# A change to a kernel

A Trainium2 kernel in raw Bass. Each change is traced through the code before it is run; then its result is given, and at the end why.

## The inputs

From the reference program:

~~~python
D_MODEL = 1024
BATCH = 1
SEQ = 256
DEPTH = 2
CHUNK = 64
N_A = DEPTH // 2
N_B = DEPTH - N_A
N_DENSE = (DEPTH + 1) // 2
N_MOE = DEPTH // 2
GMLP_CHUNK = 128
A_FFN = 6 * D_MODEL
A_HALF = A_FFN // 2
A_GROUPS = 8
A_GROUP_DIM = A_HALF // A_GROUPS
B_HEAD_DIM = 64
B_HEADS = D_MODEL // B_HEAD_DIM
Q_BLOCK = 128
D_FF = ((8 * D_MODEL // 3 + 255) // 256) * 256
N_EXPERTS = 8
TOP_K = 2
D_EXPERT = 7 * D_MODEL // 2
RMS_EPS = 1e-6
NEG_INF = -1e30
HEAD_DIM = 64
ROT_DIM = HEAD_DIM // 4
ROPE_THETA = 500000.0
DIL_GROUPS = ((128, 1), (512, 4), (2048, 16))
HEADS_PER_DIL_GROUP = 2
N_HEADS_A = len(DIL_GROUPS) * HEADS_PER_DIL_GROUP
N_HEADS_B = 6
N_HEADS_M = 4
MOBA_BLOCK = 256
MOBA_TOPK = 3
MOBA_Q_CHUNK = 32
N_MEM = 256
D_FF_2 = 4 * D_MODEL
N_BRANCH = 3
WIDTH_A = N_HEADS_A * HEAD_DIM
WIDTH_A_OUT = HEADS_PER_DIL_GROUP * HEAD_DIM
WIDTH_B = N_HEADS_B * HEAD_DIM
WIDTH_M = N_HEADS_M * HEAD_DIM
D_IN = 3 * WIDTH_A + 3 * WIDTH_B + WIDTH_M + N_BRANCH * D_MODEL
def setup_inputs(seed=0):
    out = dict(first_inputs(seed))
    for name, value in second_inputs(seed + 1).items():
        if name != "x":
            out[name + "_2"] = value
    return out
def setup_inputs(seed=0):
    import zlib
    import numpy as np
    out = dict(_drawn_inputs(seed))
    spreads = {}
    factors = {'a_v_norm_g': 3.173,
     'kv_norm_g': 8.0,
     'kv_b_f': 3.658,
     'k_norm_g': 3.925,
     'b_norm_g': 4.478,
     'q_norm_g': 8.0,
     'norm_mix_2': 3.945,
     'norm_mem_2': 8.0}
    for name, (base, spread) in spreads.items():
        noise = np.random.default_rng([zlib.crc32(name.encode()), seed]).standard_normal(out[name].shape)
        drawn = base * np.exp(spread * noise) if base else spread * noise
        out[name] = jnp.asarray(drawn.astype(out[name].dtype))
    for name, factor in factors.items():
        out[name] = (out[name] * factor).astype(out[name].dtype)
    return out
~~~

## The kernel

This version passes the check below. Parts that the changes do not touch are left out, as marked.

~~~python
from contextlib import ExitStack
import concourse.bass as bass
from concourse import mybir
F32 = mybir.dt.float32
F32R = mybir.dt.float32r
BF16 = mybir.dt.bfloat16
I32 = mybir.dt.int32
U32 = mybir.dt.uint32
ALU = mybir.AluOpType
ACT = mybir.ActivationFunctionType
AX = mybir.AxisListType
P = 128
S = 256
NT = S // P
D = 1024
KC = D // P
BANK = 512
# ... lines 18 to 20 left out
A_HALF = 3072
A_GROUPS = 8
# ... lines 23 to 26 left out
HEADS = D // HD
# ... lines 28 to 39 left out
ROT = 8
UNIT = 2048
RING = 3
AHEAD = RING - 1
E_RAW = 7
C_ID, C_TRI, C_IOTA, C_ONES, C_COS = 0, 128, 256, 384, 640
N_MASK = 6
C_SIN = C_COS + NT * ROT
N_CST = C_SIN + NT * ROT
G_A, G_F, G_KV, G_B, G_BT = 0, 8, 16, 24, 32
G_M = 40
G_K, G_Q, G_BF, G_L = 48, 49, 50, 51
N_SML = G_L + DEPTH * 3 * KC
GATES = [0, 1, 4, 5, 2, 3]
QKVG = [("kv", 0), ("kv", 1), ("bi", 0), ("bi", 1), ("kv", 2), ("kv", 3), ("bi", 2), ("bi", 3)]
def unit_numbers():
    first, layer = [], []
    two = lambda *k: [(*k, 0), (*k, 1)]
    for c in range(NA):
        first += two("av", c)
# ... lines 60 to 87 left out
T_FIRST = ([("nA", g) for g in range(4)] + [("wsT", i) for i in range(2)] + [("sp", j) for j in range(2 * A_GROUPS)]
# ... lines 89 to 97 left out
NOT_SPLIT = ("wsT", "sp", "fT", "kT", "qT", "qT2", "kT2")
# ... lines 99 to 116 left out
PROJ = {k: n for n, k in enumerate([("av", c) for c in range(NA)] + QKVG + [("in", c) for c in range(NQ)] + [("mk", 0)]
# ... lines 118 to 121 left out
NORMS = {k: n for n, k in enumerate(["A", "V", "F", "KV", "K", "Q", "M", "X", "Mem", "U"])}
LATE = {k: n for n, k in enumerate(["A", "F", "KV", "M", "X", "Mem", "U"])}
XRS = {k: n for n, k in enumerate(["O0", "O", "M", "Y0", "Y"])}
H_STAGE = {k: n for n, k in enumerate(["A", "F", "B", "X", "U"])}
# ... lines 126 to 138 left out
CAUSAL, NEAR, D4, D4OFF, D16, D16OFF = range(N_MASK)
# ... lines 140 to 172 left out
def program(nc, x, mem, cst_d, masks_d, sml_d, gv_d, gm_d, gfin_d, a_w_spatial, kv_f, m_w_router, w_first, w_expert,
            w_layer, out):
    ctx = ExitStack()
    with ctx:
        def sb(name, shape, dt=F32):
            return ctx.enter_context(nc.sbuf_tensor(name, shape, dt))
        def sem(name):
            return ctx.enter_context(nc.semaphore(name))
# ... lines 181 to 185 left out
        x_hi = sb("x_hi", [P, KC, S], F32R)
        x_lo = sb("x_lo", [P, KC, S], F32R)
        t_hi = sb("t_hi", [P, KC, S], F32R)
        t_lo = sb("t_lo", [P, KC, S], F32R)
        gu = sb("gu", [P, NT, BANK])
        pr = sb("pr", [P, NT, BANK])
        arena = sb("arena", [P, 6 * NT * D])
        qz = sb("qz", [P, HEADS, S])
        kT = sb("kT", [P, KC, S])
        cst = sb("cst", [P, N_CST])
        sml = sb("sml", [P, N_SML])
        identb = sb("identb", [P, P], BF16)
        maskb = sb("maskb", [P, N_MASK, P], BF16)
# ... lines 199 to 203 left out
        sd = sb("sd", [P, 2 * HEADS])
        rs = sb("rs", [P, 2 * HEADS])
        rsn = sb("rsn", [P, len(LATE), NT])
        ssv = sb("ssv", [P, NT, NA])
        nmx = sb("nmx", [P, 2, 8])
        sums = sb("sums", [P, NT, HEADS])
        rsum = sb("rsum", [P, NT, HEADS])
        npass_i = sb("npass_i", [P, 1], I32)
        ident = cst[:, C_ID:C_ID + P]
        tri = cst[:, C_TRI:C_TRI + P]
        iota = cst[:, C_IOTA:C_IOTA + P]
# ... lines 215 to 221 stand in the diff
        gv_b = slab(3, A_HALF)
        wsT = slab(4, A_GROUPS * P, at=D).rearrange("p (g i) -> p g i", g=A_GROUPS)
        ws = slab(5, A_GROUPS * P).rearrange("p (g j) -> p g j", g=A_GROUPS)
        wsr = slab(5).rearrange("p (t g i) -> p t g i", t=NT, g=A_GROUPS)
        k_t = slab(0).rearrange("p (t n) -> p t n", t=NT)
        v_t = slab(1).rearrange("p (t n) -> p t n", t=NT)
        q_t = slab(2).rearrange("p (t n) -> p t n", t=NT)
        gate_t = slab(3).rearrange("p (t n) -> p t n", t=NT)
        sq_t = slab(4).rearrange("p (t n) -> p t n", t=NT)
        sel = slab(5).rearrange("p (h j) -> p h j", h=HEADS)
        fz = sq_t[:, 0, 0:S]
        fa = sq_t[:, 0, S:2 * S]
        fe = sq_t[:, 0, 2 * S:3 * S]
        ncum = sq_t[:, 1, 0:S]
        diag = pr[:, :, 0:P]
# ... lines 237 to 239 left out
        comb = slab(0, S, at=D + 512)
# ... lines 241 to 257 left out
        rot = pr[:, :, :].rearrange("p t n -> p (t n)")[:, 0:768].rearrange("p (f g h r) -> p f g h r", f=4, g=2, h=12)
        gfin = slab(0, D)
        Y = ctx.enter_context(nc.psum_tensor("Y", [P, 4, BANK], F32))
        U = ctx.enter_context(nc.psum_tensor("U", [P, 2, BANK], F32))
# ... lines 262 to 264 left out
        p_sb = gu[:, :, :].rearrange("p a n -> p (a n)")
        pT_sb = pr[:, :, :].rearrange("p a n -> p (a n)")
        def pair(n):
            return [U[:, t, :] for t in range(NT)] if n % 2 == 0 else [Y[:, t, :] for t in range(NT)]
        side = [Y[:, NT + t, :] for t in range(NT)]
        def branch_banks(br):
            return {0: [Y[:, 0, :], Y[:, 1, :]], 2: [U[:, 0, :], U[:, 1, :]], 1: [Y[:, 2, :], Y[:, 3, :]]}[br]
        def tokens(e):
            return slice(e % 2 * SLOTS, (e % 2 + 1) * SLOTS)
        def hid_banks(key):
            return pair(1 if key[1] == 1 else 0)
# ... lines 276 to 282 stand in the diff
        s_wf = sem("s_wf")
        s_wr = sem("s_wr")
        s_gm = sem("s_gm")
        s_mem = sem("s_mem")
        s_gfin = sem("s_gfin")
        s_zero = sem("s_zero")
        s_bf = sem("s_bf")
        loaded = [sem(f"loaded{i}") for i in range(RING)]
        hi_ready = sem("hi_ready")
# ... lines 292 to 294 left out
        t_split = sem("t_split")
        t_done = sem("t_done")
# ... lines 297 to 359 left out
        def filled(key, l=None):
            n = T_NUM[key] + 1
            return n if l is None else l * N_TL + n
# ... lines 363 to 383 left out
        def layer_gain(l, j):
            at = G_L + (l * 3 + j) * KC
            return sml[:, at:at + KC]
# ... lines 387 to 397 left out
        def o0_no(l=None):
            return 2 if l is None else 2 + 2 * l + 2
        def o_no(t, l=None):
            return t + 1 if l is None else l * NT + NT + t + 1
        def unit_slot(u):
            return u % RING
        def e_raw(k):
            i = k % E_RAW
# ... lines 406 to 415 stand in the diff
            sp.wait_ge(xr_ready, xr_no("O"))
            sp.sem_inc(e_lo, E_RAW)
            npass = sp.alloc_register("npass")
            with sp.Fori(0, npass) as ps:
                base = sp.snap(ps * N_EU)
                for k in range(N_EU):
                    if k == E_RAW - RING:
                        sp.wait_ge(lo_ready, N_FIRST)
                    sp.wait_ge(e_lo, base + (k + 1))
                    sp.dma_start(e_raw(k), w_expert[k]).then_inc(e_loaded[k % E_RAW], 16)
                sp.wait_ge(r_done, 1)
                sp.reg_load(npass, npass_i[0:1, 0:1])
            passes = sp.value_load(npass_i[0:1, 0:1], min_val=1, max_val=2)
            units = sp.snap(passes * N_EU + E_RAW)
            sp.wait_ge(e_lo, units)
            for l in range(DEPTH):
                for u in range(N_FIRST, N_FIRST + N_LAYER):
                    if u == N_FIRST + RING:
                        sp.wait_ge(h_done, h_no("X", 1, l))
                        sp.dma_start(memr, mem.rearrange("b (t p) d -> p (b t) d", p=P)).then_inc(s_mem, 16)
                    sp.wait_ge(lo_ready, l * N_LAYER + (u + 1 - RING))
                    sp.dma_start(raw[:, unit_slot(u), :], w_layer[l, u - N_FIRST]).then_inc(loaded[unit_slot(u)], 16)
            for t in range(NT):
                sp.wait_ge(xr_ready, xr_no("M") + DEPTH * 2 + t + 1)
                sp.dma_start(out[0, t * P:(t + 1) * P, :], xr[:, t, :]).then_inc(s_out, 16)
# ... lines 441 to 449 stand in the diff
            pool.wait_ge(xr_ready, xr_no("O"))
            pool.dma_start(gm_b, gm_d.partition_broadcast(P)).then_inc(s_gm, 16)
            pool.wait_ge(o_done, o_no(1, DEPTH - 1))
            pool.dma_start(gfin, gfin_d.partition_broadcast(P)).then_inc(s_gfin, 16)
        @block.scalar
        def _(act):
            at = [0]
            def hi(u, l=None):
                s = unit_slot(u)
                n = LANDED[u]
                act.wait_ge(loaded[s], n if l is None else l * (N_LAYER // RING * 16) + n)
                if u >= RING:
                    n = u + 1 - RING
                    act.wait_ge(unit_used, n if l is None else l * N_LAYER + n)
                act.activation(w_hi[:, s, :], raw[:, s, :], ACT.Copy).then_inc(hi_ready, 1)
            def ahead(key, l=None):
                end = N_FIRST if l is None else N_FIRST + N_LAYER
                while at[0] < min(UNITS[key] + AHEAD + 1, end):
                    hi(at[0], l)
                    at[0] += 1
            def root(key, n, l=None):
                act.wait_ge(n_var, norm_no(key, l))
                act.activation(sd[:, 0:n], var[:, 0:n], ACT.Sqrt).then_inc(n_sd, 1)
                if key in LATE:
                    act.wait_ge(rs_ready, rs_no(key, l))
            def split_rows(name, dest, gain, l=None, groups=4, start=0):
                for g in range(start, groups):
                    act.wait_ge(t_filled, filled((name, g), l))
                    b = T_BANK[name, g]
                    t, k0, tok = token_tile(g)
                    if gain is None:
                        last = act.activation(dest[:, k0:k0 + 4, tok], T[:, b, :].rearrange("p (k n) -> p k n", k=4), ACT.Copy)
                    else:
                        for i in range(4):
                            last = act.activation(dest[:, k0 + i, tok], T[:, b, i * P:(i + 1) * P], ACT.Copy,
# ... lines 485 to 492 left out
            def gains(c):
                return sml[:, c:c + KC]
# ... lines 495 to 500 left out
            def hidden(key, func, norm, l=None, width=BANK):
# ... lines 502 to 506 left out
                for t in range(NT):
                    last = act.activation(gu[:, t, 0:width], hid_banks(key)[t][:, 0:width], func, scale=late(norm, t))
# ... lines 509 to 523 left out
            def split_hidden(key, chunks, l=None):
                buf = key[1] % 2
                for b in range(chunks // 2):
                    k = (*key, b) if chunks == 4 else key
                    act.wait_ge(t_filled, filled(k, l))
                    d = t_hi[:, 4 * buf + 2 * b:4 * buf + 2 * b + 2, :]
                    act.activation(d.rearrange("p k n -> p (k n)"), T[:, T_BANK[k], :], ACT.Copy).then_inc(t_split, 1)
            def split_o0(dest, chunks, l=None):
                act.wait_ge(o0_turned, 1 if l is None else l + 2)
                for g in range(2):
                    k = slice(4 * g, min(4 * g + 4, chunks))
                    n = k.stop - k.start
                    act.activation(dest[:, k, 0:P], Y[:, g, 0:n * P].rearrange("p (k n) -> p k n", k=n),
                                   ACT.Copy).then_inc(o0_hi, 1)
            def softmax(items, beside, l=None):
                beside(-1)
                for i in range(-1, len(items)):
# ... lines 541 to 543 left out
                    if i + 1 == len(items):
                        split_o0(*((x_hi, KC) if l is None else (t_hi, 6)), l)
# ... lines 546 to 548 left out
                    act.wait_ge(mx_ready, item_no(i + 1, l))
                    at_col = 0
                    for j, (o, tiles) in enumerate(outs):
                        w = len(tiles) * P
                        last = act.activation(p_sb[:, at_col:at_col + w], logit_bank[:, at_col:at_col + w], ACT.Exp,
                                              bias=nmx[:, (i + 1) % 2, j:j + 1], accum_out=sums[:, t, o:o + 1])
                        at_col += w
                    last.then_inc(p_ready, 1)
            def pT_copy(i, l):
# ... lines 558 to 566 stand in the diff
            for c in range(NA):
                evac(("av", c), lambda t: v_a[:, t, c * BANK:(c + 1) * BANK], ACT.Gelu, pair(c), "A")
            root("V", NT)
            def spatial():
                for j in range(1, NT * A_GROUPS, 2):
                    t, g = j // A_GROUPS, j % A_GROUPS
# ... lines 573 to 578 stand in the diff
            mlp("fu", "fd", NF, 2, 1, ACT.Silu, "F")
            split_moved("nKV", x_hi, gains(G_KV), ("fd", NF - 2), ("fd", NF - 1), ("kv", 0, 0))
            root("KV", NT)
            def evac_part(key, banks):
                name, c = key
                dest = {"kv": (k_t, v_t), "bi": (q_t, gate_t)}[name][c // 2]
                evac(key, lambda t: dest[:, t, c % 2 * BANK:(c % 2 + 1) * BANK],
                     ACT.Sigmoid if name == "bi" and c >= 2 else ACT.Copy, banks, "KV")
            evac_part(QKVG[0], pair(0))
# ... lines 588 to 590 left out
            evac_part(QKVG[1], pair(1))
            ahead(("bi", 0, 0))
            root("K", 2 * HEADS)
            for n in range(2, 4):
                evac_part(QKVG[n], pair(n))
# ... lines 596 to 616 left out
            split_rows("oT", x_hi, None, start=2)
            split_moved("nM", x_hi, gains(G_M), ("bo", 2), ("bo", 3), ("bo", 3))
# ... lines 619 to 623 left out
            def gather_hi(e, b, n):
                act.wait_ge(e_gath, n)
                act.activation(x_hi[:, 4 * b:4 * b + 4, tokens(e)], Y[:, 3 - b, :].rearrange("p (k n) -> p k n", k=4),
                               ACT.Copy).then_inc(e_ghi, 1)
            def output():
                for n in range(2):
                    last = act.activation(ye[:, n * BANK:(n + 1) * BANK], Y[:, n, :], ACT.Copy)
                last.then_inc(e_y, 1)
            npass = act.alloc_register("npass")
            with act.Fori(0, npass) as ps:
# ... lines 634 to 638 left out
                def e_hi_next():
# ... lines 640 to 643 left out
                    act.activation(w_hi[:, s, :], e_raw(k), ACT.Copy).then_inc(e_hi, 1)
# ... lines 645 to 654 left out
                for g in range(N_STEP):
# ... lines 656 to 664 left out
                    act.activation(gu[:, 0, :], U[:, 0, :], ACT.Silu).then_inc(e_silu, 1)
# ... lines 666 to 668 left out
                    act.activation(t_hi[:, 4 * (g % 2):4 * (g % 2) + 4, 0:SLOTS],
                                   T[:, g % 2, :].rearrange("p (k n) -> p k n", k=4), ACT.Copy).then_inc(e_thi, 1)
# ... lines 671 to 678 left out
            for l in range(DEPTH):
                at[0] = max(at[0], N_FIRST) if l == 0 else at[0] - N_LAYER
                while at[0] < N_FIRST + AHEAD - 1:
                    hi(at[0], l)
                    at[0] += 1
                split_rows("nX", x_hi, layer_gain(l, 0), l, groups=2)
                while at[0] < N_FIRST + AHEAD:
                    hi(at[0], l)
                    at[0] += 1
                split_rows("nX", x_hi, layer_gain(l, 0), l, start=2)
                ahead(("in", 0, 0), l)
                root("X", NT, l)
                for c in range(NQ):
                    evac(("in", c), lambda t: qkv[:, t, c * BANK:(c + 1) * BANK], ACT.Copy, pair(c), "X", l)
# ... lines 693 to 696 left out
                evac(("mk", 0), lambda t: km[:, t, :], ACT.Copy, pair(NQ), "Mem", l)
# ... lines 698 to 712 left out
                act.wait_ge(t_filled, filled(("oT2", 2), l))
                act.activation(t_hi[:, 0:4, P:S], T[:, 0, :].rearrange("p (k n) -> p k n", k=4), ACT.Copy).then_inc(t_split, 1)
                act.wait_ge(t_filled, filled(("oT2", 3), l))
                act.activation(t_hi[:, 4:6, P:S], T[:, 1, 0:S].rearrange("p (k n) -> p k n", k=2), ACT.Copy).then_inc(t_split, 1)
                evac_gate(NG - 1)
                ahead(("pj", 1), l)
                split_rows("yT", x_hi, None, l, groups=2)
                ahead(("pj", 2), l)
                split_rows("yT", x_hi, None, l, start=2)
                split_moved("nU", x_hi, layer_gain(l, 2), ("wo", 2), ("wo", 3), ("mu", 0, 0), l)
                root("U", NT, l)
                mlp("mu", "md", NU, 4, 2, ACT.Relu, "U", l)
                ahead(("md", NU - 1, 1), l)
            for t in range(NT):
                act.wait_ge(n_var, norm_no("X") + DEPTH * 3 + t)
                act.activation(sd[:, t:t + 1], var[:, t:t + 1], ACT.Sqrt).then_inc(n_sd, 1)
        @block.vector
        def _(dve):
# ... lines 731 to 736 left out
            def lo(u, l=None):
                s = unit_slot(u)
                dve.wait_ge(hi_ready, u + 1 if l is None else l * N_LAYER + (u + 1))
                dve.tensor_tensor(w_lo[:, s, :], raw[:, s, :], w_hi[:, s, :].bitcast(F32), ALU.subtract).then_inc(lo_ready, 1)
            def ahead(key, l=None):
                end = N_FIRST if l is None else N_FIRST + N_LAYER
                while at[0] < min(UNITS[key] + AHEAD + 1, end):
                    lo(at[0], l)
# ... lines 745 to 758 left out
            def refine(n, dest, start=0):
                c = slice(start, start + n)
                order(dve.reciprocal(rs[:, c], sd[:, c]))
                order(dve.tensor_tensor(sd[:, c], rs[:, c], rs[:, c], ALU.mult))
                order(dve.tensor_tensor(sd[:, c], sd[:, c], var[:, c], ALU.mult))
                order(dve.tensor_scalar(sd[:, c], sd[:, c], -0.5, 1.5, ALU.mult, ALU.add))
                return dve.tensor_tensor(dest, rs[:, c], sd[:, c], ALU.mult)
            def split_rows(name, hi_d, lo_d, gain, l=None, groups=4, start=0):
                for g in range(start, groups):
# ... lines 768 to 778 left out
                    last.then_inc(t_done, 1)
# ... lines 780 to 786 left out
            def gains(c):
                return sml[:, c:c + KC]
            def gated(key, other, l=None):
                if key != ("au", 0):
                    ahead((*key, 1), l)
                if key[1] > 0:
                    before = (key[0], key[1] - 1)
                    dve.wait_ge(t_filled, filled((*before, 1) if key[0] != "fu" else before, l))
                dve.wait_ge(hid_act, hid(key, l))
                for t in range(NT):
                    if key[0] == "fu":
                        last = dve.scalar_tensor_tensor(pr[:, t, 0:256], hid_banks(key)[t][:, 256:512], late("F", t),
                                                        gu[:, t, 0:256], ALU.mult, ALU.mult)
                    else:
                        last = dve.tensor_tensor(pr[:, t, :], gu[:, t, :], other(key[1], t), ALU.mult)
# ... lines 802 to 813 left out
            def split_hidden(key, chunks, l=None):
                buf = key[1] % 2
                for b in range(chunks // 2):
# ... lines 817 to 819 left out
                    dve.tensor_tensor(t_lo[:, sl, :].rearrange("p k n -> p (k n)"), T[:, T_BANK[k], :],
                                      t_hi[:, sl, :].rearrange("p k n -> p (k n)").bitcast(F32),
                                      ALU.subtract).then_inc(t_done, 1)
            def add_and_split(before, key, after, name, gain, l=None):
# ... lines 824 to 826 left out
                split_rows(name, x_hi, x_lo, gain, l, groups=2)
# ... lines 828 to 830 left out
                split_rows(name, x_hi, x_lo, gain, l, start=2)
# ... lines 832 to 839 left out
            def softmax(items, beside, finish, l=None):
                for i in range(-1, len(items)):
                    if i >= 0:
                        n = sum(len(o[1]) for o in items[i][1]) * P
                        dve.wait_ge(p_turned, item_no(i, l))
                        dve.tensor_copy(pT_sb[:, BANK:n], U[:, 1, 0:n - BANK]).then_inc(pT_v, 1)
# ... lines 846 to 851 left out
                                          AX.X, ALU.max, negate=True).then_inc(mx_ready, 1)
                    beside(i)
                    if i + 1 == len(items):
                        split_o0(*((x_hi, x_lo, KC) if l is None else (t_hi, t_lo, 6)), l)
                    if i >= 0 and (i + 1 == len(items) or items[i + 1][0] != items[i][0]):
                        dve.wait_ge(pv_done, item_no(i, l))
                        finish(items[i][0])
            def over_sums(t, n):
                order(dve.reciprocal(rsum[:, t, 0:n], sums[:, t, 0:n]))
# ... lines 861 to 881 stand in the diff
                                        T[:, T_BANK["wsT", i], :]).then_inc(t_done, 1)
                    dve.wait_ge(t_done, filled(("wsT", 1)))
                    dve.memset(wsT[HD:P, :, 0:HD], 0.0)
                dve.wait_ge(proj_out, proj(("av", c)))
                for t in range(NT):
                    vs = v_a[:, t, c * BANK:(c + 1) * BANK]
                    last = dve.scalar_tensor_tensor(pr[:, t, :], vs, 1.0, vs, ALU.mult, ALU.mult,
                                                    accum_out=ssv[:, t, c:c + 1])
                order(last)
                if c == 0:
                    dve.wait_ge(s_gv, 16)
# ... lines 893 to 898 stand in the diff
            for t in range(NT):
                dve.tensor_scalar(wsr[:, t, :, :].rearrange("p g i -> p (g i)"), wsT[:, :, :].rearrange("p g i -> p (g i)"),
                                  rs[:, t:t + 1], None, ALU.mult).then_inc(v_ready, 1)
            ahead(("au", 0, 1))
            for j in range(0, NT * A_GROUPS, 2):
                t, g = j // A_GROUPS, j % A_GROUPS
                dve.wait_ge(t_filled, filled(("sp", j)))
                dve.tensor_scalar(v_a[:, t, g * A_GD:(g + 1) * A_GD], T[:, T_BANK["sp", j], 0:A_GD],
                                  sml[:, G_BT + g:G_BT + g + 1], None, ALU.add).then_inc(sp_v, 1)
            dve.wait_ge(sp_v, A_GROUPS * NT // 2)
            dve.wait_ge(sp_a, A_GROUPS * NT // 2)
            dve.sem_inc(t_done, NT * A_GROUPS)
# ... lines 911 to 920 left out
            for t in range(NT):
                last = dve.tensor_scalar(diag[:, t, :], ident, late("KV", t), None, ALU.mult)
            last.then_inc(f_diag, 1)
            dve.tensor_copy(sel, ident[:, 0:HEADS].unsqueeze(2).to_broadcast([P, HEADS, P]))
# ... lines 925 to 943 left out
            split_rows("nB", t_hi, t_lo, gains(G_B), groups=2)
            ahead(("kv", 1, 0))
            split_rows("nB", t_hi, t_lo, gains(G_B), start=2)
# ... lines 947 to 953 left out
            dve.wait_ge(t_filled, filled(("fT", 0)))
            order(dve.tensor_copy(fe[0:HEADS, :], T[0:HEADS, 0, S:2 * S]))
            dve.tensor_tensor(fz[0:HEADS, :], T[0:HEADS, 0, 0:S], fe[0:HEADS, :], ALU.mult).then_inc(t_done, 1)
            dve.wait_ge(t_done, filled(("fT", 0)))
            order(dve.tensor_scalar(fz[0:HEADS, :], fz[0:HEADS, :], sml[0:HEADS, G_BF:G_BF + 1], None, ALU.add))
# ... lines 959 to 963 left out
            for g in range(4):
                dve.wait_ge(t_filled, filled(("kT", g)))
                dve.tensor_scalar(kT[:, 2 * g:2 * g + 2, :].rearrange("p k n -> p (k n)"), T[:, T_BANK["kT", g], :],
                                  sml[:, G_K:G_K + 1], None, ALU.mult).then_inc(t_done, 1)
# ... lines 968 to 972 left out
            for g in range(4):
                dve.wait_ge(t_filled, filled(("qT", g)))
                for half in range(2):
                    r = slice(half * HD, (half + 1) * HD)
                    last = dve.tensor_scalar(qz[r, 4 * g + half:4 * g + 4:2, :],
                                             T[r, T_BANK["qT", g], :].rearrange("p (k n) -> p k n", k=2),
                                             sml[r, G_Q:G_Q + 1], HD ** -0.5, ALU.mult, ALU.mult)
                last.then_inc(t_done, 1)
# ... lines 981 to 998 left out
            split_rows("oT", x_hi, x_lo, None, start=2)
# ... lines 1000 to 1008 left out
            order(dve.tensor_copy(lg, U[:, :, N_EXP:2 * N_EXP]))
            order(dve.tensor_tensor(lg, U[:, :, 0:N_EXP], lg, ALU.add))
# ... lines 1011 to 1040 left out
            order(dve.scalar_tensor_tensor(place[:, :, 0:N_EXP], U[:, :, 16:16 + N_EXP], 1.0, chosen, ALU.add, ALU.mult))
            dve.tensor_scalar(place[:, :, 0:N_EXP], place[:, :, 0:N_EXP], -1.0, None, ALU.add)
            order(dve.tensor_reduce(most[:, 0:1], U[:, 0, 32:32 + N_EXP], AX.X, ALU.max))
# ... lines 1044 to 1053 left out
            def gather_lo(e, b, n):
                dve.wait_ge(e_ghi, n)
                dve.tensor_tensor(x_lo[:, 4 * b:4 * b + 4, tokens(e)], Y[:, 3 - b, :].rearrange("p (k n) -> p k n", k=4),
                                  x_hi[:, 4 * b:4 * b + 4, tokens(e)].bitcast(F32), ALU.subtract).then_inc(e_glo, 1)
# ... lines 1058 to 1062 left out
            with dve.Fori(0, npass) as ps:
# ... lines 1064 to 1083 left out
                for g in range(N_STEP):
# ... lines 1085 to 1087 left out
                    dve.tensor_tensor(pr[:, 0, :], gu[:, 0, :], U[:, 1, :], ALU.mult).then_inc(e_hid, 1)
# ... lines 1089 to 1092 left out
                    dve.tensor_tensor(t_lo[:, sl, 0:SLOTS], T[:, g % 2, :].rearrange("p (k n) -> p k n", k=4),
# ... lines 1094 to 1097 left out
                    if s == 3:
                        dve.wait_ge(e_turn, n0 + (e + 1))
                        dve.tensor_copy(comb, Y[:, 2, 0:S]).then_inc(e_comb, 1)
# ... lines 1101 to 1107 left out
            for l in range(DEPTH):
                at[0] = max(at[0], N_FIRST) if l == 0 else at[0] - N_LAYER
                def lo_until(u):
                    while at[0] < u:
                        lo(at[0], l)
# ... lines 1113 to 1118 left out
                split_rows("nX", x_hi, x_lo, layer_gain(l, 0), l, groups=2)
# ... lines 1120 to 1124 left out
                split_rows("nX", x_hi, x_lo, layer_gain(l, 0), l, start=2)
# ... lines 1126 to 1155 left out
                for g in range(4):
                    dve.wait_ge(t_filled, filled(("qT2", g), l))
# ... lines 1158 to 1162 left out
                    last.then_inc(t_done, 1)
                ahead_gate(1)
                for g in range(4):
                    dve.wait_ge(t_filled, filled(("kT2", g), l))
                    dve.tensor_copy(kT[:, 2 * g:2 * g + 2, :].rearrange("p k n -> p (k n)"),
                                    T[:, T_BANK["kT2", g], :]).then_inc(t_done, 1)
# ... lines 1169 to 1172 left out
                for g, n in ((2, 4), (3, 2)):
                    dve.wait_ge(t_split, split(("oT2", g), l))
                    k = slice(4 * (g - 2), 4 * (g - 2) + n)
                    dve.tensor_tensor(t_lo[:, k, P:S], T[:, g % 2, 0:n * P].rearrange("p (k n) -> p k n", k=n),
                                      t_hi[:, k, P:S].bitcast(F32), ALU.subtract).then_inc(t_done, 1)
# ... lines 1178 to 1210 left out
                after_h("U", l)
                row_scale(h, "U", l)
                mlp("mu", "md", NU, 4, 2, lambda c, t: gu[:, t, :], l)
# ... lines 1214 to 1230 left out
        def _(pe):
# ... lines 1232 to 1240 left out
            def up_moved(key, banks, name, rows, ready, l=None):
                for t, hf in ((0, 0), (0, 1), (1, 0), (1, 1)):
                    if (t, hf) == (0, 1):
                        ready(1)
                        turn_rows(name, rows, l, start=2)
                    pe.wait_ge(lo_ready, used((*key, hf), l))
                    pe.wait_ge(t_done, filled((name, 2 * t + hf), l))
                    last = up_tile(key, hf, t, banks, x_hi, x_lo)
                    if t == 1:
                        last.then_inc(unit_used, 1)
            def turn_first(name, rows, ready, l=None):
                ready(0)
                turn_rows(name, rows, l, groups=2)
# ... lines 1254 to 1307 left out
            def out_moved(key, turned, rows, ready, between, l=None, beside_first=False):
                part = lambda i: (x_hi[:, 2 * i:2 * i + 2, :], x_lo[:, 2 * i:2 * i + 2, :])
                for t, i in ((0, 0), (0, 1), (1, 0), (1, 1)):
                    if (t, i) == (0, 1):
                        ready(1)
                        turn_rows(turned, rows, l, start=2)
                    if t == 0:
                        pe.wait_ge(lo_ready, used((key, i), l))
                    if t == 1 or not beside_first:
                        pe.wait_ge(t_done, filled((turned, 2 * t), l))
# ... lines 1318 to 1320 left out
                pe.wait_ge(t_done, filled((turned, 3), l))
                down_last_two([(key, 2), (key, 3)], [part(2), part(3)], between, l)
            def fill(key, l=None):
                prev = T_PREV[key]
                if prev is not None:
                    pe.wait_ge(t_done, filled(prev, l))
                return T[:, T_BANK[key], :]
            def turn_rows(name, rows, l=None, groups=4, start=0):
                for g in range(start, groups):
                    bank = fill((name, g), l)
                    t, k0, tok = token_tile(g)
                    for i in range(4):
                        c = (k0 + i) * P
                        last = pe.transpose(bank[:, i * P:(i + 1) * P], rows[:, t, c:c + P], ident)
                    last.then_inc(t_filled, 1)
            def turn_hidden(key, chunks, l=None):
                pe.wait_ge(hid_ready, hid(key, l))
                for b in range(chunks // 2):
                    k = (*key, b) if chunks == 4 else key
                    bank = fill(k, l)
                    for i in range(2):
                        for t in range(NT):
                            c = (2 * b + i) * P
                            last = pe.transpose(bank[:, i * S + t * P:i * S + (t + 1) * P], pr[:, t, c:c + P], ident)
                    last.then_inc(t_filled, 1)
            def project(key, n, a_hi, a_lo, l=None):
                if n >= 2:
                    pe.wait_ge(proj_out, proj(key, l) - 2)
                up(key, pair(n), a_hi, a_lo, l)
            def mlp(name, dname, n_chunks, chunks, per, between, l=None, moved=None):
                def downs(c, units):
                    last_fill = (name, c, chunks // 2 - 1) if chunks == 4 else (name, c)
                    pe.wait_ge(t_done, filled(last_fill, l))
                    for i in units:
                        sl = slice(4 * (c % 2) + 2 * i, 4 * (c % 2) + 2 * i + 2)
                        key = (dname, c, i) if per == 2 else (dname, c)
                        down(key, t_hi[:, sl, :], t_lo[:, sl, :], c == 0 and i == 0, False, l)
                for c in range(n_chunks):
                    banks = hid_banks((name, c))
                    if c == 0 and moved is not None:
                        up_moved((name, 0), banks, *moved, l)
                    else:
                        if c >= 2:
                            pe.wait_ge(hid_ready, hid((name, 0 if c == 2 else c - 1), l))
                        up((name, c), banks, x_hi, x_lo, l)
# ... lines 1366 to 1376 left out
                pe.wait_ge(t_done, filled((name, c, 1) if chunks == 4 else (name, c), l))
                k0 = [4 * (m % 2) + 2 * i for m, i in last_two]
                down_last_two([(dname, m, i) if per == 2 else (dname, m) for m, i in last_two],
                              [(t_hi[:, k:k + 2, :], t_lo[:, k:k + 2, :]) for k in k0], between, l)
            def spatial():
                for j in range(NT * A_GROUPS):
                    t, g = j // A_GROUPS, j % A_GROUPS
                    pe.wait_ge(v_ready, t + 1)
                    if j < 2:
                        bank = fill(("sp", j))
                    else:
                        pe.wait_ge((sp_v, sp_a)[j % 2], j // 2)
                        bank = T[:, T_BANK["sp", j], :]
                    pe.matmul(bank[:, 0:A_GD], wsr[:, t, g, :], v_a[:, t, g * A_GD:(g + 1) * A_GD], start=True, stop=True)\
                        .then_inc(t_filled, 1)
            def turn_o0(chunks, l=None):
                pe.wait_ge(*((xr_ready, xr_no("O0")) if l is None else (o_done, o_no(0, l))))
                for c in range(chunks):
                    last = pe.transpose(Y[:, c // 4, c % 4 * P:(c % 4 + 1) * P], xr[:, 0, c * P:(c + 1) * P], ident)
                last.then_inc(o0_turned, 1)
            def softmax(items, value, beside, l=None):
                def logits(i):
# ... lines 1399 to 1401 left out
                    for o, tiles in items[i][1]:
                        for head, kp, kt, v, mask, forget in tiles:
# ... lines 1404 to 1409 left out
                            if mask is not None:
                                last = pe.matmul(dst, identb[:, :], maskb[:, mask, :], start=False, stop=True)
# ... lines 1412 to 1415 left out
                for i in range(len(items)):
# ... lines 1417 to 1419 left out
                    for j in range(n):
                        last = pe.transpose(U[:, j // 4, j % 4 * P:(j % 4 + 1) * P], p_sb[:, j * P:(j + 1) * P], ident)
# ... lines 1422 to 1427 left out
                    pe.wait_ge(pT_a, item_no(i, l))
                    pe.wait_ge(pT_v, item_no(i, l))
                    if i >= 1 and items[i - 1][0] != t:
                        pe.wait_ge(o_done, o_no(t - 1, l))
                    j = 0
                    for o, tiles in outs:
                        for m, tile in enumerate(tiles):
                            last = pe.matmul(o_bank[:, o * HD:(o + 1) * HD], pT_sb[:, j * P:(j + 1) * P], value(tile),
# ... lines 1436 to 1448 stand in the diff
                        for q in range(4):
                            last = pe.transpose(bank[:, q * P:(q + 1) * P], ws[:, 4 * i + q, :], ident)
                        last.then_inc(t_filled, 1)
            pe.wait_ge(proj_out, proj(("av", NA - 1)))
            mlp("au", "ad", NA, 4, 2, lambda: turn_first("nF", h, h_tile("A")))
            mlp("fu", "fd", NF, 2, 1, lambda: turn_first("nKV", h, h_tile("F")), moved=("nF", h, h_tile("A")))
            for n in range(4):
                if n == 0:
                    up_moved(QKVG[0], pair(0), "nKV", h, h_tile("F"))
                else:
                    if n == 2:
                        pe.wait_ge(t_done, filled(("nB", 3)))
                    if n >= 2:
                        pe.wait_ge(proj_out, proj(QKVG[n]) - 2)
                    for hf in range(2):
                        up_unit(QKVG[n], hf, pair(n), *((x_hi, x_lo) if QKVG[n][0] == "kv" else (t_hi, t_lo)))
                        if n == 1 and hf == 0:
                            turn_rows("nB", h, start=2)
                if n == 0:
                    turn_rows("nB", h, groups=2)
            pe.wait_ge(s_wf, 16)
            bank = fill(("fT", 0))
            for n, part in enumerate((x_hi, x_lo)):
                for kc in range(KC):
# ... lines 1473 to 1478 stand in the diff
            def turn_heads(name, rows):
                for g in range(4):
                    bank = fill((name, g))
                    for i in range(2):
                        for t in range(NT):
                            c = (2 * g + i) * P
                            last = pe.transpose(bank[:, i * S + t * P:i * S + (t + 1) * P], rows[:, t, c:c + P], ident)
                    last.then_inc(t_filled, 1)
            for hf in range(2):
                beside_unit(("kv", 2), hf, True, x_hi, x_lo)
            pe.wait_ge(v_ready, NT + 1)
            turn_heads("kT", k_t)
            beside_unit(("kv", 3), 0, False, x_hi, x_lo)
            pe.wait_ge(v_ready, NT + 2)
            turn_heads("qT", q_t)
            beside_unit(("kv", 3), 1, False, x_hi, x_lo)
            pe.wait_ge(t_done, filled(("qT", 3)))
            pe.wait_ge(proj_out, proj(("bi", 1)))
            pe.wait_ge(ncum_ready, 1)
            pe.wait_ge(s_bf, 2)
            def beside1(i):
                for n in BESIDE1[i + 1]:
                    u, t = n // NT, n % NT
                    beside_half(("bi", 2 + u // 2), u % 2, t, t_hi, t_lo, signal=bi_tile0 if n == 6 else None)
# ... lines 1503 to 1505 left out
            out_moved("bo", "oT", xr, o_tile, lambda: turn_first("nM", h, h_tile("B")), beside_first=True)
            pe.wait_ge(r_wr, 1)
            for t in range(NT):
                if t == 1:
                    h_tile("B")(1)
                    turn_rows("nM", h, start=2)
                pe.wait_ge(t_done, filled(("nM", 2 * t + 1)))
                for n, part in enumerate((x_hi, x_lo)):
                    for kc in range(KC):
                        last = pe.matmul(U[:, t, 0:2 * N_EXP], part[:, kc, t * P:(t + 1) * P], wr2[:, kc, :],
# ... lines 1516 to 1518 left out
            pe.matmul(U[:, 0, 16:16 + N_EXP], tri, chosen[:, 0, :], start=True, stop=True)
            pe.matmul(U[:, 1, 16:16 + N_EXP], ones, chosen[:, 0, :], start=True, stop=False)
            pe.matmul(U[:, 1, 16:16 + N_EXP], tri, chosen[:, 1, :], start=False, stop=True)
            pe.matmul(U[:, 0, 32:32 + N_EXP], ones, chosen[:, 0, :], start=True, stop=False)
            pe.matmul(U[:, 0, 32:32 + N_EXP], ones, chosen[:, 1, :], start=False, stop=True).then_inc(r_place, 1)
# ... lines 1524 to 1537 left out
            with pe.Fori(0, npass) as ps:
# ... lines 1539 to 1546 left out
                def e_up(g):
# ... lines 1548 to 1552 left out
                    for j in range(4):
# ... lines 1554 to 1556 left out
                        for q in range(4):
                            kc = 4 * (j % 2) + q
                            w = slice(q * BANK, (q + 1) * BANK)
                            last = products(U[:, j // 2, :], x_hi[:, kc, tok], x_lo[:, kc, tok], w_hi[:, r, w], w_lo[:, r, w],
                                            kc == 0, kc == KC - 1)
                        last.then_inc(e_used, 1)
                def e_down(g, units):
# ... lines 1564 to 1567 left out
                    for i in units:
# ... lines 1569 to 1571 left out
                        for q in range(2):
                            c = 4 * (g % 2) + 2 * i + q
                            for n in range(2):
                                w = slice(q * D + n * BANK, q * D + (n + 1) * BANK)
                                last = products(Y[:, n, :], t_hi[:, c, 0:SLOTS], t_lo[:, c, 0:SLOTS], w_hi[:, r, w], w_lo[:, r, w],
                                                s == 0 and i == 0 and q == 0, s == NS - 1 and i == 1 and q == 1)
                        last.then_inc(e_used, 1)
                for g in range(N_STEP):
# ... lines 1580 to 1590 left out
                    if s == 3:
                        pe.wait_ge(e_add, scat0 + (e * E_SCAT + 4))
                        for t in range(NT):
                            last = pe.transpose(Y[:, 2, t * P:(t + 1) * P], dispg[:, t, :], ident)
# ... lines 1595 to 1600 left out
                    for q in range(4):
                        last = pe.transpose(T[:, g % 2, q * P:(q + 1) * P], pr[:, 0, q * P:(q + 1) * P], ident)
# ... lines 1603 to 1614 left out
            for l in range(DEPTH):
                if l == 0:
                    turn_first("nX", h, h_tile("X", l), l)
                for c in range(NQ):
                    if c == 0:
                        up_moved(("in", 0), pair(0), "nX", h, h_tile("X", l), l)
                    else:
                        project(("in", c), c, x_hi, x_lo, l)
                    if c in (1, 2):
                        pe.wait_ge(s_mem, l * 16 + 16)
                        turn_rows("nMem", memr, l, groups=2 * c, start=2 * c - 2)
                pe.wait_ge(t_done, filled(("nMem", 3), l))
                project(("mk", 0), NQ, t_hi, t_lo, l)
                def gates(b):
                    key, hf = gate_unit(b)
                    beside_unit(key, hf, b == 0, x_hi, x_lo, l)
                def gates_half(n):
                    key, hf = gate_unit(n // NT)
                    beside_half(key, hf, n % NT, x_hi, x_lo, l)
# ... lines 1634 to 1642 left out
                for name, cols in (("qT2", q_at), ("kT2", k_at)):
                    for g in range(4):
                        bank = fill((name, g), l)
                        for i in range(2):
                            rows, c = cols[2 * g + i]
                            for t in range(NT):
                                last = pe.transpose(bank[:, i * S + t * P:i * S + (t + 1) * P], rows[:, t, c:c + P], ident)
                        last.then_inc(t_filled, 1)
                    gates(1 if name == "qT2" else 2)
                pe.wait_ge(t_done, filled(("kT2", 3), l))
# ... lines 1653 to 1659 left out
                for g, n in ((2, 4), (3, 2)):
                    bank = fill(("oT2", g), l)
                    for i in range(n):
                        c = (4 * (g - 2) + i) * P
                        last = pe.transpose(bank[:, i * P:(i + 1) * P], xr[:, 1, c:c + P], ident)
# ... lines 1665 to 1667 left out
                def branch_part(kc, t):
# ... lines 1669 to 1677 left out
                    for n in range(2):
                        w = slice(q * D + n * BANK, q * D + (n + 1) * BANK)
                        last = products(branch_banks(br)[n], t_hi[:, kc, tok], t_lo[:, kc, tok], w_hi[:, s, w], w_lo[:, s, w],
# ... lines 1681 to 1690 left out
                pe.wait_ge(t_done, filled(("oT2", 3), l))
                for kc in range(KB):
                    if kc == 4:
                        turn_first("yT", xr, y_rows, l)
                    branch_part(kc, 1)
                out_moved("wo", "yT", xr, y_rows, lambda l=l: turn_first("nU", h, h_tile("U", l), l), l)
                def next_layer(l=l):
                    if l + 1 < DEPTH:
                        turn_first("nX", h, h_tile("X", l + 1), l + 1)
                mlp("mu", "md", NU, 4, 2, next_layer, l, moved=("nU", h, h_tile("U", l)))
def constants(np):
    i = np.arange(P)
    q, k = i[:, None], i[None, :]
    c = np.zeros((P, N_CST), np.float32)
# ... lines 1705 to 1746 left out
def kernel(**inputs):
# ... lines 1748 to 1752 left out
    sml = np.zeros((P, N_SML), f32)
    for at, name in ((G_A, "a_norm_g"), (G_F, "f_norm_g"), (G_KV, "kv_norm_g"), (G_B, "b_norm_g"), (G_M, "m_norm_g")):
        sml[:, at:at + KC] = a[name].reshape(KC, P).T
    sml[:, G_BT:G_BT + A_GROUPS] = a["a_b_spatial"][0].T
    sml[:, G_K] = np.tile(a["k_norm_g"], 2)
    sml[:, G_Q] = np.tile(a["q_norm_g"][0], 2)
# ... lines 1759 to 1764 left out
    cst, masks = constants(np)
# ... lines 1766 to 1777 left out
~~~

## The check

Each version is built for the chip and then run in the instruction-level simulator with its race detector on. The run must end, and the outputs must be finite and agree with the reference within bounds. A version can fail by a data race, a semaphore race, a deadlock, NaN or inf, wrong values, a read of memory that it has not written, or a refusal by the build. The simulator fills memory that was never written with NaN and refuses most reads of bytes that still belong to an earlier tile.

## Change 1, to the kernel above

~~~diff
--- before.py
+++ after.py
@@ -215,7 +215,7 @@
         iota8 = cst[:, C_IOTA:C_IOTA + N_EXP]
         ones = cst[:, C_ONES:C_ONES + P]
         ones2 = cst[:, C_ONES:C_ONES + S]
-        mask_f = pr[:, :, :].rearrange("p t n -> p (t n)")[:, 0:N_MASK * P]
+        mask_f = gu[:, :, :].rearrange("p t n -> p (t n)")[:, 0:N_MASK * P]
         def slab(n, width=NT * D, at=0):
             return arena[:, n * NT * D + at:n * NT * D + at + width]
         v_a = slab(0, NT * A_HALF).rearrange("p (t n) -> p t n", t=NT)
@@ -276,7 +276,9 @@
         def gate_unit(b):
             return ("in", NQ + GATES[b // 2]), b % 2
         s_const = sem("s_const")
-        s_x = sem("s_x")
+        s_x = [sem(f"s_x{t}") for t in range(NT)]
+        s_rest = sem("s_rest")
+        s_warm = sem("s_warm")
         s_mask = sem("s_mask")
         s_wsp = sem("s_wsp")
         s_gv = sem("s_gv")
@@ -406,10 +408,12 @@
             return slab(2 + i) if i < E_RAW - RING else raw[:, i - (E_RAW - RING), :]
         @block.sync
         def _(sp):
-            sp.dma_start(h[:, :, :], x.rearrange("b (t p) d -> p (b t) d", p=P)).then_inc(s_x, 16)
-            sp.dma_start(cst[:, :], cst_d).then_inc(s_const, 16)
+            sp.dma_start(ident, cst_d[:, C_ID:C_ID + P]).then_inc(s_const, 16)
+            sp.dma_start(h[:, 0, :], x[0, 0:P, :]).then_inc(s_x[0], 16)
             sp.dma_start(sml[:, :], sml_d).then_inc(s_const, 16)
             for u in range(N_FIRST):
+                if u == 1:
+                    sp.dma_start(h[:, 1, :], x[0, P:S, :]).then_inc(s_x[1], 16)
                 if u >= RING:
                     sp.wait_ge(lo_ready, u + 1 - RING)
                 sp.dma_start(raw[:, unit_slot(u), :], w_first[u]).then_inc(loaded[unit_slot(u)], 16)
@@ -441,9 +445,11 @@
             sp.wait_ge(s_out, NT * 16)
         @block.gpsimd
         def _(pool):
+            pool.wait_ge(loaded[1], 16)
+            pool.dma_start(gv_b, gv_d.partition_broadcast(P)).then_inc(s_gv, 16)
+            pool.dma_start(ws, a_w_spatial[0].rearrange("g i j -> i g j")).then_inc(s_wsp, 16)
             pool.dma_start(mask_f, masks_d).then_inc(s_mask, 16)
-            pool.dma_start(ws, a_w_spatial[0].rearrange("g i j -> i g j")).then_inc(s_wsp, 16)
-            pool.dma_start(gv_b, gv_d.partition_broadcast(P)).then_inc(s_gv, 16)
+            pool.dma_start(cst[:, P:N_CST], cst_d[:, P:N_CST]).then_inc(s_rest, 16)
             pool.dma_start(wf[:, :, :], kv_f.rearrange("(kc p) n -> p kc n", p=P)).then_inc(s_wf, 16)
             pool.dma_start(wr[:, :, :], m_w_router[0].rearrange("(kc p) n -> p kc n", p=P)).then_inc(s_wr, 16)
             pool.memset(qz[:, :, :], 0.0).then_inc(s_zero, 1)
@@ -558,9 +564,11 @@
                 act.wait_ge(p_turned, item_no(i, l))
                 act.activation(pT_sb[:, 0:BANK], U[:, 0, :], ACT.Copy).then_inc(pT_a, 1)
             act.wait_ge(s_const, 32)
+            act.activation(sd[:, 0:1], sml[:, 0:1], ACT.Copy)
             split_rows("nA", x_hi, gains(G_A), groups=2)
             hi(0)
-            at[0] = 1
+            hi(1)
+            at[0] = 2
             split_rows("nA", x_hi, gains(G_A), start=2)
             ahead(("av", 0, 0))
             root("A", NT)
@@ -573,6 +581,7 @@
                     act.wait_ge(t_filled, filled(("sp", j)))
                     act.activation(v_a[:, t, g * A_GD:(g + 1) * A_GD], T[:, T_BANK["sp", j], 0:A_GD], ACT.Identity,
                                    bias=sml[:, G_BT + g:G_BT + g + 1]).then_inc(sp_a, 1)
+            act.wait_ge(s_bf, 2)
             mlp("au", "ad", NA, 4, 2, ACT.Gelu, "A", beside=spatial)
             split_moved("nF", x_hi, gains(G_F), ("ad", NA - 1, 0), ("ad", NA - 1, 1), ("fu", 0, 0))
             root("F", NT)
@@ -861,21 +870,20 @@
                 return dve.tensor_tensor(xr[:, t, 0:n * HD].rearrange("p (o d) -> p o d", d=HD),
                                          o_bank[:, 0:n * HD].rearrange("p (o d) -> p o d", d=HD),
                                          rsum[:, t, 0:n].unsqueeze(2).to_broadcast([P, n, HD]), ALU.mult)
+            dve.memset(x_lo[:, 4:8, :].bitcast(F32), 0.0).then_inc(s_warm, 1)
             dve.wait_ge(s_const, 32)
-            dve.wait_ge(s_x, 16)
             split_rows("nA", x_hi, x_lo, gains(G_A), groups=2)
             lo(0)
-            at[0] = 1
+            lo(1)
+            at[0] = 2
             split_rows("nA", x_hi, x_lo, gains(G_A), start=2)
             ahead(("av", 0, 0))
+            for t in range(NT):
+                dve.wait_ge(s_x[t], 16)
             row_scale(h, "A")
-            dve.wait_ge(s_mask, 16)
-            dve.tensor_copy(identb[:, :], ident).then_inc(s_bf, 1)
-            dve.tensor_copy(maskb[:, :, :].rearrange("p m n -> p (m n)"), mask_f).then_inc(s_bf, 1)
-            dve.wait_ge(s_bf, 2)
             for c in range(NA):
                 ahead(("av", c, 1))
-                if c == 1:
+                if c == 3:
                     for i in range(2):
                         dve.wait_ge(t_filled, filled(("wsT", i)))
                         dve.tensor_copy(wsT[:, 4 * i:4 * i + 4, :].rearrange("p g n -> p (g n)"),
@@ -893,6 +901,11 @@
                 for t in range(NT):
                     vs = v_a[:, t, c * BANK:(c + 1) * BANK]
                     last = dve.tensor_tensor(vs, vs, gv_b[:, c * BANK:(c + 1) * BANK], ALU.mult)
+            dve.wait_ge(s_mask, 16)
+            dve.tensor_copy(identb[:, :], ident).then_inc(s_bf, 1)
+            dve.tensor_copy(maskb[:, :, :].rearrange("p m n -> p (m n)"), mask_f).then_inc(s_bf, 1)
+            dve.wait_ge(s_bf, 2)
+            dve.wait_ge(s_rest, 16)
             order(dve.tensor_reduce(ss[:, :], ssv[:, :, :], AX.X, ALU.add))
             dve.tensor_scalar(var[:, 0:NT], ss[:, :], 1.0 / A_HALF, EPS, ALU.mult, ALU.add).then_inc(n_var, 1)
             inverse(NT, "V")
@@ -1436,13 +1449,21 @@
                                              start=m == 0, stop=m == len(tiles) - 1)
                             j += 1
                     last.then_inc(pv_done, 1)
+            def keep_warm(n):
+                for i in range(n):
+                    pe.matmul(U[:, 0, :], x_lo[:, 6, 0:P], x_lo[:, 4:6, :].rearrange("p k n -> p (k n)"), start=True, stop=True)
+            pe.wait_ge(s_warm, 1)
+            keep_warm(6)
             pe.wait_ge(s_const, 32)
-            pe.wait_ge(s_x, 16)
-            turn_rows("nA", h)
-            pe.wait_ge(t_done, filled(("nA", 3)))
+            x_rows = lambda t: pe.wait_ge(s_x[t], 16)
+            turn_first("nA", h, x_rows)
+            keep_warm(8)
             for c in range(NA):
-                project(("av", c), c, x_hi, x_lo)
                 if c == 0:
+                    up_moved(("av", 0), pair(0), "nA", h, x_rows)
+                else:
+                    project(("av", c), c, x_hi, x_lo)
+                if c == 2:
                     pe.wait_ge(s_wsp, 16)
                     for i in range(2):
                         bank = fill(("wsT", i))
@@ -1473,6 +1494,7 @@
                     last = pe.matmul(bank[0:HEADS, 0:S], wf[:, kc, :], part[:, kc, :].bitcast(F32),
                                      start=n == 0 and kc == 0, stop=n == 1 and kc == KC - 1)
             pe.wait_ge(f_diag, 1)
+            pe.wait_ge(s_rest, 16)
             for t in range(NT):
                 last = pe.matmul(bank[0:HEADS, S + t * P:S + (t + 1) * P], ones[:, 0:HEADS], diag[:, t, :], start=True, stop=True)
             last.then_inc(t_filled, 1)
~~~

### Trace

1. Hunks in order.
 - `mask_f` moves from `pr` to `gu` (768 fp32 columns).
 - `s_x` becomes one semaphore per token tile; `s_rest` and `s_warm` are new.
 - SP loads `ident`, `h[:, 0, :]`, `sml`, then `h[:, 1, :]` just before unit 1.
 - Pool waits `loaded[1]`, reorders its loads and fetches the rest of `cst` with `s_rest`.
 - ACT writes `sd[:, 0:1]`, runs `hi(1)` early, and waits `s_bf` before the `au` mlp.
 - DVE zeroes `x_lo[:, 4:8, :]`, runs `lo(1)` early, moves the mask casts after the `av` loop, and takes `wsT` at c == 3.
 - PE gains `keep_warm(6)` and `keep_warm(8)` into `U[:, 0, :]`, splits the `nA` turn with `turn_first` and `up_moved`, and takes `wsT` after c == 2.
 - PE waits `s_rest` before `ones`.

2. `mask_f` in `gu`: who else touches `gu` before the casts? The first printed writer in program order is `hidden`, `last = act.activation(gu[:, t, 0:width], ...)`. ACT now runs `act.wait_ge(s_bf, 2)` before `mlp("au", ...)`. The two increments of `s_bf` are on the casts that read `ident` and `mask_f`, and the second cast waits nothing else than `s_mask` at 16, the only DMA on that semaphore. The wait of 2 closes the write after read. `pr` is now free for the squares at c = 0.

3. Constants. `s_const` gets 16 from `ident` and 16 from `sml`; every wait is 32, so both are fully landed. The columns from P on come under `s_rest`. DVE waits 16 after the `av` loop and PE waits 16 before `ones`. The printed router matmuls with `tri` and `ones` come later on PE. ACT's new copy reads `sml[:, 0:1]` after 32, and its `sd` column is written again in `root("A", NT)` only after `n_var`, which DVE raises downstream of ACT's own splits. Nothing is left open there in the printed lines.

4. x and deadlock. `h[:, 0, :]` raises `s_x[0]`; PE's `x_rows(0)` precedes groups 0 and 1. `up_moved` calls `ready(1)` before groups 2 and 3, and DVE waits both entries before `row_scale(h, "A")`. Can PE stall? At (0, 0) it needs the lo of unit 0 and `t_done` of `("nA", 0)`; DVE does groups 0 and 1, then `lo(0)`, `lo(1)`. At (0, 1) PE turns groups 2 and 3 before waiting for unit 1. `hi(1)` waits only for `loaded[1]`, whose first DMA needs no earlier consumption because u = 1 is below RING = 3. DVE reaches groups 2 and 3 after `lo(1)`. No cycle is seen.

5. Pool's wait on `loaded[1]` at 16: could increments of a second load satisfy it? Unit 4 on that slot waits `lo_ready` at 2, so `lo(1)` must be done, which followed `hi(1)` and its full 16. The first load alone meets the wait. `s_gv` is then awaited at c == 0, after `lo(1)` in any case, so no cycle forms.

6. `wsT` shifts. PE fills both banks after project c = 2, and DVE copies them at c == 3; the order in T (`nA`, then `wsT`, then `sp`) is unchanged in `T_FIRST`. PE's project for c = 3 waits `proj_out` at a level earlier chunks raise by ACT, so it does not depend on the DVE copy. The `v_ready` use of `wsT` is after the loop. This holds.

7. `keep_warm(6)`. It reads `x_lo[:, 6, 0:P]` as stationary and `x_lo[:, 4:6, :]` as 512 moving columns, writing one full bank `U[:, 0, :]`, within the one-bank limit. `pe.wait_ge(s_warm, 1)` follows the memset that covers chunks 4 to 7, so these bytes are written. When does DVE overwrite `x_lo`? Only behind group 0's and 1's `t_filled`, incremented by later transposes on PE. The Trainium skill's TensorE page says matmuls start and complete in program order, and a transpose is a matmul, so those increments come after the six reads. Ordered.

8. `keep_warm(8)` stands after `turn_first("nA", h, x_rows)`. The PE sequence is: wait `s_x[0]`; four transposes for g = 0, `t_filled` 1; four for g = 1, `t_filled` 2; then eight matmuls each reading `x_lo[:, 6, 0:P]` and `x_lo[:, 4:6, :]`; then `up_moved`. What does DVE do meanwhile? It runs `split_rows("nA", x_hi, x_lo, gains(G_A), groups=2)`, that is g = 0 and g = 1. `token_tile` is not printed, but `up_moved` waits `filled((name, 2 * t + hf))` for tile t and half hf of KC, and ACT writes `dest[:, k0:k0 + 4, tok]`-style blocks, so g = 1 is t = 0, k0 = 4, tokens 0:128. DVE's result for it goes to `x_lo[:, 4:8, 0:128]`.

9. Does that overlap? The stationary operand `x_lo[:, 6, 0:P]` is exactly chunk 6 of the written block; the moving operand `x_lo[:, 4:6, :]` covers chunks 4 and 5, tokens 0:128 included. Overlap is full on those bytes.

10. Is there an order between them? DVE's write for g = 1 can start once `t_filled` shows 2 and ACT has done its hi half (`t_split`). Both follow the g = 1 transposes, which precede the eight matmuls on PE. The matmuls in `keep_warm` carry no `then_inc`, so a wait can cover them only through a later PE increment. In the other direction, PE's first wait on `t_done` is inside `up_moved`, after `keep_warm(8)`. So neither read before write nor write before read is enforced. Could the DVE body wait on something else of PE? Its lines 768 to 778 are left out. PE's next printed increments (`t_filled` of group 2, `unit_used`) come after (0, 0) of `up_moved`, which waits `t_done` of group 0 and `lo_ready` of unit 0. DVE's `lo(0)` stands after both groups, so if group 1's split waited for such an increment the program would deadlock. No working wait can therefore exist.

11. Timing does not separate them either. Eight 512-column matmuls occupy PE for roughly 2 to 3.5 µs by the TensorE page's cold and warm gaps, while the ACT copies and DVE subtracts of group 1 fall in a comparable span after `t_filled`. The products themselves are discarded, because `av` chunk 0 restarts `U` with start, so values are unharmed.

12. Remaining: `bitcast(F32)` on the memset feeding an F32R matmul operand; the Trainium skill does not say whether the build objects. `U[:, 0, :]` has no printed reader before ACT evacuates chunk 0.

13. Weighing: the unordered pair in step 10 holds on every schedule, PE reading `x_lo[:, 4:7, 0:128]` while DVE writes it. The other changes close. The forecast is that the race detector reports PE's warm-up read against DVE's split write; a build refusal of the memset operand is the lesser possibility.

Verdict before the run: it fails with a data race (chance of passing: 10 in 100).

### Result

The version failed with a data race.

~~~text
RaceCondition: Single-core race (core 0)
WRITE(x_lo) without proper synchronization with prior op READ(x_lo) which is PE instruction #22, but this WRITE is only synchronized with PE instructions through #14.
Prior Instruction I-9278 :  PE Matmult out=[dt.float32@U_set:[[1024, 128], [1, 512]]] in=[dt.float32r@x_lo_set+1024:[[2048, 128], [1, 512]], dt.float32r@x_lo_set+1536:[[2048, 128], [1, 128]]] start_tensor_calc=True stop_tensor_calc=True tile_size=(128, 128) tile_position=(0, 0) 
Current Instruction I-5646 : DVE TensorScalarPtr wait:S[t_split]>=2 out=[dt.float32r@x_lo_set+1024:[[2048, 128], [1, 128]]] in=[dt.float32@T_set+512:[[1024, 128], [1, 128]], dt.float32@sml_set+4:[[99, 128], [1, 1]], dt.float32@x_hi_set+1024:[[2048, 128], [1, 128]]] op0=AluOpType.mult reverse0=False op1=AluOpType.subtract reverse1=False apply_transpose=False is_tensor_scalar_addr=False is_scalar_tensor_tensor=True is_tensor_tensor_scan=False negate_second_output=False 
~~~

## Trying a fix

Step 10 found this fault. PE #22 is a `keep_warm(8)` matmul reading `x_lo`; DVE's split write waits `t_split` at 2, which covers PE only through #14. The warm-up needs operands nobody writes then: `t_lo`, first written by the `au` hidden split.

~~~diff
--- before.py
+++ after.py
@@ -871,5 +871,5 @@
                                          o_bank[:, 0:n * HD].rearrange("p (o d) -> p o d", d=HD),
                                          rsum[:, t, 0:n].unsqueeze(2).to_broadcast([P, n, HD]), ALU.mult)
-            dve.memset(x_lo[:, 4:8, :].bitcast(F32), 0.0).then_inc(s_warm, 1)
+            dve.memset(t_lo[:, 4:8, :].bitcast(F32), 0.0).then_inc(s_warm, 1)
             dve.wait_ge(s_const, 32)
             split_rows("nA", x_hi, x_lo, gains(G_A), groups=2)
@@ -1452,5 +1452,5 @@
             def keep_warm(n):
                 for i in range(n):
-                    pe.matmul(U[:, 0, :], x_lo[:, 6, 0:P], x_lo[:, 4:6, :].rearrange("p k n -> p (k n)"), start=True, stop=True)
+                    pe.matmul(U[:, 0, :], t_lo[:, 6, 0:P], t_lo[:, 4:6, :].rearrange("p k n -> p (k n)"), start=True, stop=True)
             pe.wait_ge(s_warm, 1)
             keep_warm(6)
~~~

Both warm-up groups then read zeroed `t_lo` chunks. DVE's first printed write there follows `t_filled` increments of `au` transposes, which PE issues after every warm-up matmul, so read before write is ordered. No space or semaphore count changes. The remaining risks are a left-out early use of `t_lo` and a second fault hidden behind this race, for instance in the moved masks or constants; the printed lines show neither. Chance of passing: 84 in 100.

The patched version passed the check.

The run confirms that the warm-up on `t_lo` passes the check, the race gone and none hidden behind it reported; the patched version was not run on a chip. The patch cures the fault: it moves the operands and adds no wait, so the warm-up may still run beside DVE's split, and it gives up nothing of the change. That the later `t_lo` writes wait for `au` transposes rests partly on left-out lines 817 to 819.

## Why change 1 failed

The rule, from the code and message: a write on one engine over bytes that another engine reads earlier needs an order, such as a wait, that covers that read, and an increment covers only the PE matmuls up to the one that carries it. Before the change no read stood in that gap: PE's first printed reads of `x_lo` followed `pe.wait_ge(t_done, filled(("nA", 3)))`.

On a chip, likely only the checker objects: the products in `U[:, 0, :]` are discarded if the first `av` product starts its group, which lies in left-out lines. Not run.

The trace in hindsight. Steps 8 to 10 decided it, and they hold: group 1's block overlaps the warm operands, and PE's next increments lie beyond a wait that DVE must satisfy first.

Step 8 inferred `token_tile`, which is left out; the offset in the message confirms chunk 4. Step 10 argued around left-out `split_rows` lines, and the wait in the message confirms it. Step 11's timing uses bf16 gaps for float32r operands, and its restart of `U` rests on left-out lines; neither was needed. Step 12's doubt is settled for the build and simulator: the failing version was built, and the patched version keeps the same `bitcast(F32)` memset form and passed.

To carry over. When filler matmuls are inserted after an increment that another engine waits for, check which engine may already overwrite their operands: matmuls without an increment are covered only by a later PE increment, not by the one before them.
